# A change to a kernel

A Trainium2 kernel in Tile. Each change is traced through the code before it is run; then its result is given, and at the end why.

## The inputs

From the reference program:

~~~python
D_MODEL = 2048
BATCH = 1
SEQ = 1024
DEPTH = 1
D_MIX = D_MODEL
POOL_WIDTH = D_MIX // 2
N_POOL_GROUPS = 4
POOL_GROUP_WIDTH = POOL_WIDTH // N_POOL_GROUPS
POOL_WINDOWS = (2, 4, 8, 16)
ATTN_WIDTH = D_MIX - POOL_WIDTH
HEAD_DIM = 128
N_HEADS = ATTN_WIDTH // HEAD_DIM
N_KV_HEADS = 2
HEAD_GROUP = N_HEADS // N_KV_HEADS
IDX_HEADS = 16
IDX_DIM = 64
TOPK_MAX = 256
ATTN_BLOCK = 128
N_BUCKETS = 32
MAX_DISTANCE = 128
N_GROUPS = 4
EXPERTS_PER_GROUP = 8
N_EXPERTS = N_GROUPS * EXPERTS_PER_GROUP
TOPK_EXPERTS = 2
D_EXPERT = D_MODEL // 4
MOE_BLOCK = 128
EPS = 1e-6
NEG_INF = -1e30
P_IN = (POOL_WIDTH + N_HEADS * HEAD_DIM + 2 * N_KV_HEADS * HEAD_DIM
        + IDX_HEADS * IDX_DIM + IDX_DIM + IDX_HEADS)
kernel_name = "hybrid_pool_dsa_hmoe_block"
_drawn_inputs = setup_inputs
def setup_inputs(seed: int = 0) -> dict:
    key = jax.random.key(seed)
    ks = jax.random.split(key, 20)
    f32 = jnp.float32
    nrm = lambda k, shape, sc: jax.random.normal(k, shape, f32) * sc
    return {
        "x": nrm(ks[0], (BATCH, SEQ, D_MODEL), 1.0),
        "c": nrm(ks[1], (BATCH, D_MODEL), 1.0),
        "w_ada": nrm(ks[2], (DEPTH, D_MODEL, 6 * D_MODEL), 0.5 * D_MODEL ** -0.5),
        "b_ada": nrm(ks[3], (DEPTH, 6 * D_MODEL), 0.02),
        "g_mix": 1.0 + nrm(ks[4], (DEPTH, D_MODEL), 0.05),
        "w_in": nrm(ks[5], (DEPTH, D_MODEL, P_IN), D_MODEL ** -0.5),
        "w_pool": nrm(ks[6], (DEPTH, N_POOL_GROUPS, POOL_GROUP_WIDTH, POOL_GROUP_WIDTH), POOL_GROUP_WIDTH ** -0.5),
        "pool_scale": 1.0 + nrm(ks[7], (DEPTH, POOL_WIDTH), 0.1),
        "rel_bias": nrm(ks[8], (N_BUCKETS, N_HEADS), 0.5),
        "w_out": nrm(ks[9], (DEPTH, D_MIX, D_MODEL), D_MIX ** -0.5),
        "g_ffn": 1.0 + nrm(ks[10], (DEPTH, D_MODEL), 0.05),
        "w_group": nrm(ks[11], (DEPTH, D_MODEL, N_GROUPS), D_MODEL ** -0.5),
        "b_group": nrm(ks[12], (DEPTH, N_GROUPS), 0.01),
        "w_router": nrm(ks[13], (DEPTH, D_MODEL, N_EXPERTS), D_MODEL ** -0.5),
        "b_router": nrm(ks[14], (DEPTH, N_EXPERTS), 0.01),
        "w_gate": nrm(ks[15], (DEPTH, N_EXPERTS, D_MODEL, D_EXPERT), D_MODEL ** -0.5),
        "w_up": nrm(ks[16], (DEPTH, N_EXPERTS, D_MODEL, D_EXPERT), D_MODEL ** -0.5),
        "w_down": nrm(ks[17], (DEPTH, N_EXPERTS, D_EXPERT, D_MODEL), D_EXPERT ** -0.5),
        "g_final": 1.0 + nrm(ks[18], (D_MODEL,), 0.05),
    }
def setup_inputs(seed=0):
    import zlib
    import numpy as np
    out = dict(_drawn_inputs(seed))
    spreads = {}
    factors = {'g_mix': 3.957, 'rel_bias': 4.409, 'g_ffn': 3.101, 'b_group': 8.0, 'b_router': 8.0}
    for name, (base, spread) in spreads.items():
        noise = np.random.default_rng([zlib.crc32(name.encode()), seed]).standard_normal(out[name].shape)
        drawn = base * np.exp(spread * noise) if base else spread * noise
        out[name] = __import__('jax').numpy.asarray(drawn.astype(out[name].dtype))
    for name, factor in factors.items():
        out[name] = (out[name] * factor).astype(out[name].dtype)
    return out
~~~

## The kernel

This version passes the check below. Parts that the changes do not touch are left out, as marked.

~~~python
import math
from collections import deque
from contextlib import ExitStack
import concourse.bass as bass
import concourse.tile as tile
from concourse import mybir
from concourse._compat import with_exitstack
F32 = mybir.dt.float32
F32R = mybir.dt.float32r
BF16 = mybir.dt.bfloat16
I32 = mybir.dt.int32
AF = mybir.ActivationFunctionType
OP = mybir.AluOpType
AX = mybir.AxisListType
PSUM = bass.MemoryType.PSUM
DRAM = bass.MemoryType.DRAM
P = 128
D = 2048
KT = D // P
# ... lines 20 to 25 stand in the diff
DE = 512
EPS = 1e-6
NEG = -1e30
GONE = -3e38
C_U, C_Q, C_K, C_V, C_QI, C_KI = 0, 1024, 2048, 2304, 2560, 3584
WIN = (2, 4, 8, 16)
def t5_steps():
    out, nxt = [], 1
    for rel in range(16, 129):
        b = int(math.log(rel / 16) / math.log(8) * 16 + 1e-9)
        while nxt <= b and nxt <= 15:
            out.append(rel)
            nxt += 1
    return out
class Later:
    def __init__(self):
        self.q = deque()
    def add(self, cost, fn):
        self.q.append((cost, fn))
    def pump(self, ns):
        while self.q and ns > 0:
            c, fn = self.q.popleft()
            fn()
            if not isinstance(c, tuple):
                ns -= c
# ... lines 51 to 53 left out
    def drain(self):
        while self.q:
            self.q.popleft()[1]()
@with_exitstack
def hybrid_block(ctx, tc, x, c, w_ada, b_ada, g_mix, w_in, w_pool, pool_scale, rel_bias, w_out,
                 g_ffn, w_group, b_group, w_router, b_router, w_gate, w_up, w_down, g_final, out,
# ... lines 60 to 62 left out
    w_ada, b_ada, g_mix, w_in = w_ada[0], b_ada[0], g_mix[0], w_in[0]
    w_pool, pool_scale, w_out, g_ffn = w_pool[0], pool_scale[0], w_out[0], g_ffn[0]
    w_group, b_group, w_router, b_router = w_group[0], b_group[0], w_router[0], b_router[0]
    w_gate, w_up, w_down = w_gate[0], w_up[0], w_down[0]
    dbg = dbg or {}
    dram = ctx.enter_context(tc.tile_pool(name="dram", bufs=1, space=DRAM))
    def scratch(name, shape):
        return dbg[name] if name in dbg else dram.tile(shape, F32, name=name)
    qT_d = scratch("qT_d", [1024, S])
    yT_d = scratch("yT_d", [1024, S])
    oT_d = scratch("oT_d", [1024, S])
    kT_d = scratch("kT_d", [256, S])
# ... lines 75 to 80 stand in the diff
    rt = ctx.enter_context(tc.tile_pool(name="rt", bufs=1, side="right"))
    psum = ctx.enter_context(tc.tile_pool(name="psum", bufs=1, space=PSUM))
    def mm_ps():
        return psum.tile([P, 512], F32, name="mm", bufs=4)
    def tr_ps():
        return psum.tile([P, 512], F32, name="tr", bufs=4)
    def split(hi, lo, src):
        nc.scalar.copy(hi, src)
        nc.vector.tensor_sub(lo, src, hi.bitcast(F32))
    def mm3(o, a, b, first, last):
        nc.tensor.matmul(o, a[0], b[0], start=first, stop=False)
        nc.tensor.matmul(o, a[0], b[1], start=False, stop=False)
        nc.tensor.matmul(o, a[1], b[0], start=False, stop=last)
    ident = cst.tile([P, P], F32, name="ident")
    before = cst.tile([P, P], BF16, name="before")
    onesb = cst.tile([P, P], BF16, name="onesb")
    nc.vector.memset(onesb, 1.0)
    ones = cst.tile([P, 32], F32, name="ones")
    nc.vector.memset(ones, 1.0)
    pid = cst.tile([P, 1], F32, name="pid")
    nc.gpsimd.iota(pid, pattern=[[0, 1]], base=0, channel_multiplier=1,
                   allow_small_or_imprecise_dtypes=True)
# ... lines 103 to 111 left out
    cs = cst.tile([P, KT], F32, name="cs")
# ... lines 113 to 115 left out
    w_ada_v = w_ada.rearrange("(p k) n -> p k n", k=KT)
    a1 = cst.tile([P, KT], F32, name="a1")
    s1 = cst.tile([P, KT], F32, name="s1")
    psc = cst.tile([P, 8], F32, name="psc")
    later = Later()
    rows = Later()
    keep = ctx.enter_context(ExitStack())
    with ExitStack() as es:
        hp = es.enter_context(tc.tile_pool(name="hp", bufs=1))
        hTh = [hp.tile([P, S], F32R, name=f"hTh{k}") for k in range(KT)]
        xnT = [[hp.tile([P, 2, HT], F32, name="xnT", tag="ring", bufs=KT) for hf in range(2)] for k in range(KT // 2)]
        hTl = [[None, None] for _ in range(KT // 2)]
        def hl(k, hf):
            return hTl[k // 2][hf][:, k % 2, :]
        ev = es.enter_context(tc.tile_pool(name="ev", bufs=4))
        wst = es.enter_context(tc.tile_pool(name="wst", bufs=2))
        sm = es.enter_context(tc.tile_pool(name="sm", bufs=3))
        jp = wst.tile([P, P], I32, name="jp", tag="wraw")
        nc.gpsimd.iota(jp, pattern=[[1, P]], base=0, channel_multiplier=-1)
        nc.vector.tensor_scalar(ident, jp, 0.0, None, op0=OP.is_equal)
        nc.vector.tensor_scalar(before, jp, 0.0, None, op0=OP.is_gt)
        def evt():
            return ev.tile([P, 528], F32, name="ev")
        with ExitStack() as e0:
            st0 = e0.enter_context(tc.tile_pool(name="st0", bufs=1))
# ... lines 141 to 146 left out
            for t in range(NB):
# ... lines 148 to 159 left out
                for k2 in range(KT // 2):
# ... lines 161 to 164 left out
                    dst = xnT[k2][hf][:, :, tc_ * P:(tc_ + 1) * P]
# ... lines 166 to 180 left out
            for cw in (512, 512, 512, 256, 256):
# ... lines 182 to 185 left out
                for part in range(2):
                    c0 = (2048 if part == 0 else 0) + j0
                    pa = tr_ps()
                    for k0 in range(0, KT, kc):
                        wt = st0.tile([P, kc, cw], F32, name="wt", tag="wa", bufs=5)
# ... lines 191 to 204 left out
                nc.vector.scalar_tensor_tensor(a1[:, ks], t1[:, :nk], 1.0, gmx[:, ks], op0=OP.add, op1=OP.mult)
                nc.vector.tensor_add(s1[:, ks], cols[:, 4:4 + nk], bsh[:, ks])
                for k2 in range(k_done // 2, (k_done + nk) // 2):
                    for hf in range(2):
                        tk = slice(hf * HT, (hf + 1) * HT)
                        hs = []
                        for j in range(2):
                            k = k2 * 2 + j
                            h = evt()[:, :HT]
                            nc.vector.tensor_scalar(h, xnT[k2][hf][:, j, :], a1[:, k:k + 1], s1[:, k:k + 1],
                                                    op0=OP.mult, op1=OP.add)
                            hs.append(h)
                        hTl[k2][hf] = hp.tile([P, 2, HT], F32R, name="hTl", tag="ring", bufs=KT)
                        for j in range(2):
# ... lines 219 to 263 stand in the diff
            hi = wst.tile([P, nk, w], F32R, name="whi")
# ... lines 265 to 272 stand in the diff
                    tk = slice(hf * HT, (hf + 1) * HT)
# ... lines 274 to 281 stand in the diff
            def it():
                m8 = p2.tile([P, 8], F32, name="m8", bufs=2)
                nc.vector.max(m8, sc[b])
                nc.vector.match_replace(sc[b], m8, sc[b], GONE)
            def fin():
                nc.vector.tensor_scalar(sc[b], sc[b], -2e38, NEG, op0=OP.is_gt, op1=OP.mult)
            for _ in range(32):
# ... lines 289 to 296 stand in the diff
                nc.vector.memset(raw[:, :, 80:], 0.0)
                nc.sync.dma_start(raw[:, :, :80],
                                  w_in[k0 * P:(k0 + 8) * P, C_KI:C_KI + 80].rearrange("(k p) n -> p k n", p=P))
                hi = wst.tile([P, 8, P], F32R, name="whi")
                lo = wst.tile([P, 8, P], F32R, name="wlo")
                split(hi, lo, raw)
                for hf in range(2):
                    tk = slice(hf * HT, (hf + 1) * HT)
# ... lines 305 to 311 stand in the diff
                nc.scalar.copy(khs[64:128, tk], khs[0:64, tk].bitcast(F32))
                nc.scalar.copy(kls[64:128, tk], kls[0:64, tk].bitcast(F32))
                wr = evt()
                nc.scalar.mul(wr[0:16, :512], ps[hf][64:80, :], 1.0 / 32.0)
                pw = tr_ps()
# ... lines 317 to 395 stand in the diff
            nc.sync.dma_start(rb, rel_bias)
            nc.sync.dma_start(r31, bass.AP(tensor=rel_bias.tensor, offset=rel_bias.offset + 31 * NH,
                                           ap=[[0, 32], [1, NH]]))
            nc.gpsimd.iota(rl, pattern=[[-1, 384]], base=255, channel_multiplier=0,
                           allow_small_or_imprecise_dtypes=True)
            nc.vector.tensor_scalar(rl, rl, 0.0, None, op0=OP.max)
            nc.vector.tensor_scalar(bk, rl, 16.0, None, op0=OP.min)
            for th in t5_steps():
                nc.vector.scalar_tensor_tensor(bk, rl, float(th), bk, op0=OP.is_ge, op1=OP.add)
            nc.vector.tensor_scalar(bk, bk, pid[:32, :], None, op0=OP.is_equal)
            nc.vector.tensor_sub(rb, rb, r31)
            for h in range(NH):
                pb = tr_ps()
                nc.tensor.matmul(pb[:, :384], rb[:, h:h + 1].to_broadcast([32, P]), bk, start=True, stop=True)
# ... lines 410 to 445 stand in the diff
                            nc.gpsimd.iota(cn, pattern=[[1, 16]], base=1, channel_multiplier=0,
                                           allow_small_or_imprecise_dtypes=True)
# ... lines 448 to 467 stand in the diff
            nc.sync.dma_start(dbg["sc"][b * P:(b + 1) * P, :(b + 1) * P], sc[b])
        keep.close()
        return
    wo1 = ctx.enter_context(ExitStack())
    wp1 = wo1.enter_context(tc.tile_pool(name="wo1", bufs=1, reuse_waits="tile"))
    def out_chunk(k0, n4):
        raw = wp1.tile([P, 2, 512], F32, name="oraw", bufs=3)
        nc.sync.dma_start(raw, w_out[k0 * P:(k0 + 2) * P, n4 * 512:(n4 + 1) * 512].rearrange("(k p) n -> p k n", p=P))
        hi = wp1.tile([P, 2, 512], F32R, name="ohi", bufs=2)
        lo = wp1.tile([P, 2, 512], F32R, name="olo", bufs=2)
        split(hi, lo, raw)
        return hi, lo
    def load_mix(hf, k, pool):
        src = yT_d if k < 8 else oT_d
        mf = wp1.tile([P, HT], F32, name="mf", bufs=2)
        nc.sync.dma_start(mf, src[(k % 8) * P:(k % 8 + 1) * P, hf * HT:(hf + 1) * HT])
        h = pool.tile([P, HT], F32R, name=f"mh{k}")
        l = pool.tile([P, HT], F32R, name=f"ml{k}")
        split(h, l, mf)
        return h, l
    mix0 = {}
    with ExitStack() as es:
        at = es.enter_context(tc.tile_pool(name="at", bufs=1, reuse_waits="tile"))
        kTh = at.tile([P, 2, S], F32R, name="kTh")
        kTl = at.tile([P, 2, S], F32R, name="kTl")
        vh = at.tile([P, NB, 256], F32R, name="vh")
        vl = at.tile([P, NB, 256], F32R, name="vl")
        tb = at.tile([P, NH, 256], F32, name="tb")
# ... lines 496 to 505 stand in the diff
        def load_q(b):
            qf = at.tile([P, NH, P], F32, name="qf", bufs=1)
            qh = at.tile([P, NH, P], F32R, name="qh", bufs=2)
            ql = at.tile([P, NH, P], F32R, name="ql", bufs=2)
            nc.sync.dma_start(qf, qT_d[:, b * P:(b + 1) * P].rearrange("(h p) t -> p h t", p=P))
            split(qh, ql, qf)
            qs[b] = (qh, ql)
        def probs(b, g):
            later.drain_to(("topk", b))
# ... lines 515 to 517 left out
            pr = []
            for hh in range(4):
                h = g * 4 + hh
                mt = at.tile([P, 256], F32, name="mt", bufs=2)
                nc.gpsimd.tensor_add(mt[:, :n - n0], sc[b][:, n0:], tb[:, h, 256 - (n - n0):])
                L = at.tile([P, S], F32, name="L", bufs=8)
# ... lines 524 to 526 left out
                for c0 in range(0, n, 512):
                    w = min(512, n - c0)
                    ps = mm_ps()
# ... lines 530 to 543 left out
                else:
                    nc.vector.tensor_scalar_mul(L[:, :n], L[:, :n], st[:, 2:3])
                pr.append(L)
            return pr
        def weigh(b, g, pr):
            po = tr_ps()
            for s_ in range(b + 1):
                pt = tr_ps()
                for hh in range(4):
                    nc.tensor.transpose(pt[:, hh * P:(hh + 1) * P], pr[hh][:, s_ * P:(s_ + 1) * P], ident)
                ph = at.tile([P, 512], F32R, name="pTh", bufs=2)
                pl_ = at.tile([P, 512], F32R, name="pTl", bufs=2)
                split(ph, pl_, pt)
                gs = slice(g * P, (g + 1) * P)
                mm3(po, (vh[:, s_, gs], vl[:, s_, gs]), (ph, pl_), s_ == 0, s_ == b)
            oe = at.tile([P, 512], F32, name="oe", bufs=2)
# ... lines 560 to 565 stand in the diff
        load_kv(0)
        for h in range(NH):
            nc.sync.dma_start(tb[:, h, :], bass.AP(tensor=tb_d.tensor, offset=tb_d.offset + h * P * 384 + 127,
                                                   ap=[[383, P], [1, 256]]))
        for b, g in order:
            if g == 0 and b + 1 < NB:
                load_q(b + 1)
            if g == 0 and b == 1:
                load_kv(1)
# ... lines 575 to 580 stand in the diff
    keep.close()
    if dbg.get("stop") == "at":
        return
    def row_bc(t, src):
        nc.sync.dma_start(t, bass.AP(tensor=src.tensor, offset=src.offset, ap=[[0, P], [1, src.shape[-1]]]))
    oh = rt.tile([P, 2, NB, NE], F32, name="oh")
    gt = rt.tile([P, 2, NB], F32, name="gt")
    rk = rt.tile([P, 2, NB], F32, name="rk")
    cnt = rt.tile([P, NE], F32, name="cnt")
    sidx = rt.tile([P, NE], I32, name="sidx")
    sgat = rt.tile([P, NE], F32, name="sgat")
    with ExitStack() as es:
        wo = es.enter_context(tc.tile_pool(name="wo", bufs=1, reuse_waits="tile"))
        slot = wo.tile([P, P], F32, name="slot")
        nc.gpsimd.iota(slot, pattern=[[1, P]], base=0, channel_multiplier=0, allow_small_or_imprecise_dtypes=True)
# ... lines 596 to 614 stand in the diff
            nc.vector.tensor_reduce(tmp[:, n:n + 1], tmp[:, :n], axis=AX.X, op=OP.max)
            nc.vector.tensor_scalar(dst, tmp[:, :n], tmp[:, n:n + 1], None, op0=OP.is_equal)
# ... lines 617 to 623 stand in the diff
            g2 = wo.tile([P, D], F32, name="rw", bufs=2)
            row_bc(g2, g_ffn)
            nc.vector.scalar_tensor_tensor(a2, a2, 1.0, g2, op0=OP.add, op1=OP.mult)
        def router(t):
            rs = slice(t * P, (t + 1) * P)
            x1 = x1s.pop(t)
            nc.sync.dma_start(ya_d[rs, :], x1)
            ss = wo.tile([P, 2], F32, name="ss2", bufs=2)
            nc.vector.tensor_reduce(ss[:, 0:1], ssq[t], axis=AX.X, op=OP.add)
            rstd(ss[:, 1:2], ss[:, 0:1])
            h2 = wo.tile([P, D], F32, name="rw", bufs=2)
            hT = wo.tile([P, KT, P], F32, name="h2T", bufs=1)
# ... lines 636 to 642 stand in the diff
                    nc.tensor.transpose(pt[:, j * P:(j + 1) * P], h2[:, k * P:(k + 1) * P], ident)
                nc.scalar.copy(hT[:, k4 * 4:k4 * 4 + 4, :], pt.rearrange("p (a b) -> p a b", b=P))
            nc.sync.dma_start(h2_d[rs, :], h2)
            pl = tr_ps()
            for k in range(KT):
                nc.tensor.matmul(pl[:, :36], hT[:, k, :], wr[:, k, :], start=(k == 0), stop=(k == KT - 1))
            lg = wo.tile([P, 36], F32, name="lg", bufs=2)
            nc.vector.tensor_add(lg, pl[:, :36], br)
            if "lg" in dbg:
                nc.sync.dma_start(dbg["lg"][t * P:(t + 1) * P, :], lg)
            tm = wo.tile([P, NE + 1], F32, name="tm", bufs=2)
            o4 = wo.tile([P, 4], F32, name="o4", bufs=2)
            m = wo.tile([P, 8], F32, name="m", bufs=2)
            ex = wo.tile([P, 4], F32, name="ex", bufs=2)
            em = wo.tile([P, NE], F32, name="em", bufs=2)
            first_max(o4, lg[:, :4], tm, m[:, 0:1], 4)
            nc.vector.tensor_scalar(m[:, 1:2], m[:, 0:1], -1.0, None, op0=OP.mult)
            nc.scalar.activation(ex, lg[:, :4], AF.Exp, bias=m[:, 1:2], scale=1.0, accum_out=m[:, 2:3])
            nc.vector.tensor_scalar(o4, o4, 1.0, -NEG, op0=OP.subtract, op1=OP.mult)
            nc.vector.tensor_tensor(em.rearrange("p (g e) -> p g e", g=NG), lg[:, 4:].rearrange("p (g e) -> p g e", g=NG),
                                    o4[:, :, None].to_broadcast([P, NG, 8]), op=OP.add)
            first_max(oh[:, 0, t, :], em, tm, m[:, 3:4], NE)
            nc.vector.scalar_tensor_tensor(em, oh[:, 0, t, :], GONE, em, op0=OP.mult, op1=OP.add)
            first_max(oh[:, 1, t, :], em, tm, m[:, 4:5], NE)
            nc.vector.tensor_sub(m[:, 5:6], m[:, 4:5], m[:, 3:4])
            nc.scalar.activation(m[:, 5:6], m[:, 5:6], AF.Exp)
            nc.vector.scalar_tensor_tensor(m[:, 6:7], m[:, 5:6], 1.0, m[:, 2:3], op0=OP.add, op1=OP.mult)
            nc.vector.reciprocal(gt[:, 0, t:t + 1], m[:, 6:7])
# ... lines 671 to 681 stand in the diff
                        tt = slice(t * P, (t + 1) * P)
# ... lines 683 to 693 stand in the diff
                    ps = banks[n4]
                    accum(ps, n4, 8, KT)
                else:
                    ps = [mm_ps() for _ in range(4)]
                    accum(ps, n4, 0, KT)
                for t in range(4):
# ... lines 700 to 714 stand in the diff
        ptb = mm_ps()
        for t in range(NB):
            ab = wo.tile([P, NE], BF16, name=f"ab{t}")
            nc.vector.tensor_add(ab, oh[:, 0, t, :], oh[:, 1, t, :])
            av.append(ab)
            pp = tr_ps()
# ... lines 721 to 723 left out
            tok = wo.tile([P, 1], F32, name="tok", bufs=2)
            nc.vector.tensor_scalar(tok, pid, float(t * P - S), None, op0=OP.add)
            for j in range(2):
                scr = wo.tile([P, NE], F32, name="scr", bufs=2)
                nc.vector.scalar_tensor_tensor(scr, pp[:, :NE], 1.0, oh[:, j, t, :], op0=OP.mult, op1=OP.mult,
# ... lines 729 to 744 left out
        nc.vector.tensor_scalar(dmp, dmp, pid, float(S), op0=OP.mult, op1=OP.add)
# ... lines 746 to 751 left out
    def gather(mo, idx, fill=False):
# ... lines 753 to 769 left out
    def chunk(mo, src):
        raw = mo.tile([P, 4, 512], F32, name="raw", bufs=4)
        nc.sync.dma_start(raw, src)
        hi = mo.tile([P, 4, 512], F32R, name="hi", bufs=4)
        lo = mo.tile([P, 4, 512], F32R, name="lo", bufs=4)
        split(hi, lo, raw)
        return hi, lo
    def expert(mo, gt2, xh, xl, wg, wu, wd, idx, gate, nxt=None):
        pgu = []
        for w in (wg, wu):
            ps = mm_ps()
            for k0 in range(0, KT, 4):
                hi, lo = chunk(mo, w[k0 * P:(k0 + 4) * P, :].rearrange("(k p) n -> p k n", p=P))
# ... lines 783 to 798 left out
        py = [mm_ps() for _ in range(4)]
        for k in range(4):
            hi, lo = chunk(mo, wd[k * P:(k + 1) * P, :].rearrange("p (a n) -> p a n", n=512))
# ... lines 802 to 804 left out
        for n4 in range(4):
            ns = slice(n4 * 512, (n4 + 1) * 512)
# ... lines 807 to 810 left out
    with ExitStack() as es:
        mo = es.enter_context(tc.tile_pool(name="mo", bufs=1, reuse_waits="tile"))
# ... lines 813 to 818 left out
        for e in range(NE):
            nxt = (lambda e=e: gather(mo, sidx[:, e + 1:e + 2])) if e + 1 < NE else None
            xe = expert(mo, gt2, *xe, w_gate[e], w_up[e], w_down[e], sidx[:, e:e + 1], sgat[:, e:e + 1], nxt)
    NOV = 16
    with ExitStack() as es:
        ov = es.enter_context(tc.tile_pool(name="ov", bufs=1, reuse_waits="tile"))
        slot = ov.tile([P, P], F32, name="slot")
        nc.gpsimd.iota(slot, pattern=[[1, P]], base=0, channel_multiplier=0, allow_small_or_imprecise_dtypes=True)
        nb = ov.tile([P, NE], F32, name="nb")
        nc.vector.tensor_scalar(nb, cnt, float(P), None, op0=OP.is_gt)
# ... lines 829 to 845 left out
        nc.gpsimd.iota(ei, pattern=[[1, NE]], base=0, channel_multiplier=0, allow_small_or_imprecise_dtypes=True)
        nc.gpsimd.iota(od, pattern=[[1, NOV]], base=0, channel_multiplier=0, allow_small_or_imprecise_dtypes=True)
# ... lines 848 to 853 left out
        nc.vector.tensor_scalar(oj, oj, 1.0, float(P), op0=OP.add, op1=OP.mult)
# ... lines 855 to 857 left out
        with tc.For_i(0, nov, 1) as it:
            with ExitStack() as e2:
                lp = e2.enter_context(tc.tile_pool(name="lp", bufs=1))
# ... lines 861 to 884 left out
                ix = lp.tile([P, 1], I32, name="oix")
# ... lines 886 to 894 left out
    with ExitStack() as es:
        fn = es.enter_context(tc.tile_pool(name="fn", bufs=1, reuse_waits="tile"))
        gf = fn.tile([P, D], F32, name="gf")
        row_bc(gf, g_final)
        for t in range(NB):
            rows = slice(t * P, (t + 1) * P)
# ... lines 901 to 911 left out
def kernel(**inputs):
# ... lines 913 to 919 left out
    for name in _INS:
        a = _np.ascontiguousarray(inputs[name])
        arrays[f"in_{name}_dram"] = a
        args.append(nc.dram_tensor(f"in_{name}_dram", a.shape, _mybir.dt.from_np(a.dtype), kind="ExternalInput").ap())
    for i, (shape, dtype) in enumerate(_OUTS):
        dt = _mybir.dt.from_np(_np.dtype(dtype))
        args.append(nc.dram_tensor(f"out_{i}_dram", shape, dt, kind="ExternalOutput").ap())
# ... lines 927 to 930 left out
~~~

## The check

Each version is built for the chip and then run in the instruction-level simulator with its race detector on. The run must end, and the outputs must be finite and agree with the reference within bounds. A version can fail by a data race, a semaphore race, a deadlock, NaN or inf, wrong values, a read of memory that it has not written, or a refusal by the build. The simulator fills memory that was never written with NaN and refuses most reads of bytes that still belong to an earlier tile. Tile gives a tile its slot at its first write; tiles of one tag take their slots in the order in which the code first writes them, while other ready work may be reordered; a deadlock over slots is found when the kernel is built.

## Change 1, to the kernel above

~~~diff
--- before.py
+++ after.py
@@ -20,6 +20,7 @@
 S = 1024
 HT = 512
 NB = S // P
+PUMP, PUMP2 = 4, 12
 NH = 8
 NE = 32
 NG = 4
@@ -75,6 +76,7 @@
     v_d = scratch("v_d", [S, 256])
     tb_d = scratch("tb_d", [NH, P * 384])
     row_d = scratch("row_d", [4, D])
+    acc_d = scratch("acc_d", [4 * P, D])
     h2_d = scratch("h2_d", [S, D])
     ya_d = scratch("ya_d", [S + P, D])
     cst = ctx.enter_context(tc.tile_pool(name="cst", bufs=1))
@@ -219,45 +221,39 @@
                             split(hTh[k2 * 2 + j][:, tk], hTl[k2][hf][:, j, :], hs[j])
                 k_done += nk
         p2 = keep.enter_context(tc.tile_pool(name="p2", bufs=1, side="right", reuse_waits="tile"))
-        khs = p2.tile([P, S], F32R, name="khs")
-        kls = p2.tile([P, S], F32R, name="kls")
-        wi = p2.tile([P, NB, 16], F32, name="wi")
         sc = [p2.tile([P, (b + 1) * P], F32, name=f"sc{b}") for b in range(NB)]
-        def ada_row(queue, pool, r, tmp, cost):
-            acc = {}
-            def step(n4, k):
-                c0 = (r + 2) * D + n4 * 512
-                if k == 0:
-                    acc["a"] = pool.tile([P, 512], F32, name="adacc", bufs=2)
-                wt = pool.tile([P, 512], F32, name="adw", bufs=2)
-                nc.scalar.dma_start(wt, w_ada_v[:, k, c0:c0 + 512])
-                if k == 0:
-                    nc.scalar.mul(acc["a"], wt, cs[:, 0:1])
-                else:
-                    pr = pool.tile([P, 512], F32, name="adp", bufs=2)
-                    nc.scalar.mul(pr, wt, cs[:, k:k + 1])
-                    nc.gpsimd.tensor_add(acc["a"], acc["a"], pr)
-            def fin(n4, a):
-                c0 = (r + 2) * D + n4 * 512
-                pa = tr_ps()
-                nc.tensor.matmul(pa[:32, :], ones, a, start=True, stop=True)
-                ro, br = tmp(), tmp()
-                nc.sync.dma_start(br[0:1, :512], b_ada[c0:c0 + 512].rearrange("(o n) -> o n", o=1))
-                nc.vector.tensor_add(ro[0:1, :512], pa[0:1, :], br[0:1, :512])
-                nc.sync.dma_start(row_d[r:r + 1, n4 * 512:(n4 + 1) * 512], ro[0:1, :512])
-            hold = {}
-            def run(n4, k):
-                step(n4, k)
-                if k == KT - 1:
-                    hold[n4] = acc["a"]
-            def run_fin(n4):
-                fin(n4, hold.pop(n4))
-            for n4 in range(4):
-                for k in range(KT):
-                    queue.add(cost, lambda n4=n4, k=k: run(n4, k))
-                    if n4 and k == 11:
-                        queue.add(0, lambda n4=n4: run_fin(n4 - 1))
-            queue.add(0, lambda: run_fin(3))
+        ad = es.enter_context(tc.tile_pool(name="ad", bufs=1, reuse_waits="tile"))
+        W = 256
+        steps = [(r, n, k) for r in range(4) for n in range(D // W) for k in range(KT)]
+        adw, adp, acc = {}, {}, {}
+        def ada_load(i):
+            r, n, k = steps[i]
+            adw[i] = ad.tile([P, W], F32, name="adw", bufs=3)
+            tc.keep_in_program_order(
+                nc.sync.dma_start(adw[i], w_ada_v[:, k, (r + 2) * D + n * W:(r + 2) * D + (n + 1) * W]))
+        def ada_mul(i):
+            r, n, k = steps[i]
+            if k == 0:
+                acc[r, n] = ad.tile([P, W], F32, name="adacc", bufs=2)
+                dst = acc[r, n]
+            else:
+                dst = adp[i] = ad.tile([P, W], F32, name="adp", bufs=3)
+            nc.scalar.mul(dst, adw.pop(i), cs[:, k:k + 1])
+        def ada_add(i):
+            r, n, k = steps[i]
+            if k:
+                nc.gpsimd.tensor_add(acc[r, n], acc[r, n], adp.pop(i))
+            if k == KT - 1:
+                nc.sync.dma_start(acc_d[r * P:(r + 1) * P, n * W:(n + 1) * W], acc.pop((r, n)))
+        def ada(i):
+            if i < len(steps):
+                ada_load(i)
+            if 0 <= i - 2 < len(steps):
+                ada_mul(i - 2)
+            if 0 <= i - 4 < len(steps):
+                ada_add(i - 4)
+        for i in range(len(steps) + 4):
+            rows.add(1, lambda i=i: ada(i))
         def load_w(col0, k0, nk, w):
             raw = wst.tile([P, nk, w], F32, name="wraw")
             nc.sync.dma_start(raw, w_in[k0 * P:(k0 + nk) * P, col0:col0 + w].rearrange("(k p) n -> p k n", p=P))
@@ -265,8 +261,9 @@
             lo = wst.tile([P, nk, w], F32R, name="wlo")
             split(hi, lo, raw)
             return hi, lo
-        def col(col0):
+        def col(col0, per_chunk, fill=()):
             ps = [mm_ps(), mm_ps()]
+            done = 0
             for k0 in range(0, KT, 8):
                 hi, lo = load_w(col0, k0, 8, P)
                 for hf in range(2):
@@ -274,8 +271,12 @@
                     for k in range(8):
                         mm3(ps[hf], (hi[:, k, :], lo[:, k, :]), (hTh[k0 + k][:, tk], hl(k0 + k, hf)),
                             k0 + k == 0, k0 + k == KT - 1)
+                        at = k0 // 8 * 16 + hf * 8 + k + 1
+                        while done < len(fill) * at // 32:
+                            fill[done]()
+                            done += 1
                 later.pump(7000)
-                rows.pump(8)
+                rows.pump(per_chunk)
             return ps
         def topk(b):
             n = (b + 1) * P
@@ -289,8 +290,12 @@
                 later.add(2 * (n + 60) / 0.96, it)
             later.add(n / 1.9 + 60, fin)
             later.add(("topk", b), lambda: None)
-        with ExitStack() as e1:
+        e1 = ExitStack()
+        with e1:
             ix = e1.enter_context(tc.tile_pool(name="ix", bufs=1, reuse_waits="tile"))
+            khs = ix.tile([P, S], F32R, name="khs")
+            kls = ix.tile([P, S], F32R, name="kls")
+            wi = ix.tile([P, NB, 16], F32, name="wi")
             ps = [mm_ps(), mm_ps()]
             for k0 in range(0, KT, 8):
                 raw = wst.tile([P, 8, P], F32, name="wraw")
@@ -305,7 +310,7 @@
                     for k in range(8):
                         mm3(ps[hf], (hi[:, k, :], lo[:, k, :]), (hTh[k0 + k][:, tk], hl(k0 + k, hf)),
                             k0 + k == 0, k0 + k == KT - 1)
-            nxt = col(C_QI)
+            nxt = col(C_QI, PUMP)
             for hf in range(2):
                 tk = slice(hf * HT, (hf + 1) * HT)
                 split(khs[0:64, tk], kls[0:64, tk], ps[hf][0:64, :])
@@ -317,79 +322,6 @@
                 for t in range(4):
                     nc.tensor.transpose(pw[:, t * 16:(t + 1) * 16], wr[0:16, t * P:(t + 1) * P], ident[:16, :16])
                 nc.vector.tensor_copy(wi[:, hf * 4:hf * 4 + 4, :], pw[:, :64].rearrange("p (a b) -> p a b", b=16))
-            for m in range(8):
-                ps = nxt
-                for a in range(2):
-                    h = m * 2 + a
-                    r0 = a * 64
-                    hs, ls = slice(r0, r0 + 64), slice(64 - r0, 128 - r0)
-                    for hf in range(2):
-                        pq = ps[hf]
-                        stk = ix.tile([P, HT], F32R, name="stk", bufs=2)
-                        nc.scalar.copy(stk[hs, :], pq[hs, :])
-                        nc.vector.tensor_sub(stk[ls, :], pq[hs, :], stk[hs, :].bitcast(F32))
-                        for t in range(4):
-                            b = hf * 4 + t
-                            n = (b + 1) * P
-                            for c0 in range(0, n, 512):
-                                w = min(512, n - c0)
-                                pd = tr_ps()
-                                nc.tensor.matmul(pd[:, :w], stk[:, t * P:(t + 1) * P], khs[:, c0:c0 + w],
-                                                 start=True, stop=False)
-                                nc.tensor.matmul(pd[:, :w], stk[:, t * P:(t + 1) * P], kls[:, c0:c0 + w],
-                                                 start=False, stop=True)
-                                rl = evt()
-                                nc.scalar.activation(rl[:, :w], pd[:, :w], AF.Relu)
-                                if h == 0:
-                                    nc.vector.tensor_scalar_mul(sc[b][:, c0:c0 + w], rl[:, :w], wi[:, b, 0:1])
-                                else:
-                                    nc.vector.scalar_tensor_tensor(
-                                        sc[b][:, c0:c0 + w], rl[:, :w], wi[:, b, h:h + 1],
-                                        sc[b][:, c0:c0 + w], op0=OP.mult, op1=OP.add)
-                if m < 7:
-                    nxt = col(C_QI + (m + 1) * P)
-            for b in range(NB):
-                dg = sc[b][:, b * P:(b + 1) * P]
-                nc.gpsimd.affine_select(dg, dg, pattern=[[-1, P]], compare_op=OP.is_ge, fill=NEG,
-                                        base=0, channel_multiplier=1)
-                if b >= 2:
-                    topk(b)
-                else:
-                    nc.vector.tensor_scalar(sc[b], sc[b], -1e29, NEG, op0=OP.is_lt, op1=OP.mult)
-            for r in (0, 1, 2):
-                ada_row(rows, ix, r, evt, 1)
-            for h in range(NH):
-                ps = col(C_Q + h * P)
-                for hf in range(2):
-                    e = evt()
-                    nc.scalar.mul(e[:, :HT], ps[hf], float(P) ** -0.5)
-                    nc.sync.dma_start(qT_d[h * P:(h + 1) * P, hf * HT:(hf + 1) * HT], e[:, :HT])
-            for g in range(2):
-                ps = col(C_K + g * P)
-                for hf in range(2):
-                    e = evt()
-                    nc.scalar.copy(e[:, :HT], ps[hf])
-                    nc.sync.dma_start(kT_d[g * P:(g + 1) * P, hf * HT:(hf + 1) * HT], e[:, :HT])
-            for hf in range(2):
-                ps = [mm_ps() for _ in range(4)]
-                for k0 in range(0, KT, 4):
-                    hi, lo = load_w(C_V, k0, 4, 256)
-                    for t in range(4):
-                        ts = slice(hf * HT + t * P, hf * HT + (t + 1) * P)
-                        for k in range(4):
-                            mm3(ps[t][:, :256], (hTh[k0 + k][:, ts], hl(k0 + k, hf)[:, t * P:(t + 1) * P]),
-                                (hi[:, k, :], lo[:, k, :]),
-                                k0 + k == 0, k0 + k == KT - 1)
-                    later.pump(3700)
-                    rows.pump(4)
-                for t in range(0, 4, 2):
-                    e = evt()
-                    for i in range(2):
-                        nc.scalar.copy(e[:, i * 256:(i + 1) * 256], ps[t + i][:, :256])
-                    r0 = hf * HT + t * P
-                    nc.sync.dma_start(v_d[r0:r0 + 256, :].rearrange("(a p) n -> p a n", p=P),
-                                      e[:, :512].rearrange("p (a n) -> p a n", n=256))
-            rows.drain()
             bk, rl = evt()[:32, :384], evt()[:32, :384]
             rb = ix.tile([32, NH], F32, name="rb")
             r31 = ix.tile([32, NH], F32, name="r31")
@@ -410,36 +342,125 @@
                 e = evt()
                 nc.scalar.copy(e[:, :384], pb[:, :384])
                 nc.sync.dma_start(tb_d[h].rearrange("(q j) -> q j", j=384), e[:, :384])
+            def score(m, ps):
+                held = {}
+                def stack(a, hf):
+                    r0 = a * 64
+                    hs, ls = slice(r0, r0 + 64), slice(64 - r0, 128 - r0)
+                    stk = held[a, hf] = ix.tile([P, HT], F32R, name="stk", bufs=4)
+                    nc.scalar.copy(stk[hs, :], ps[hf][hs, :])
+                    nc.vector.tensor_sub(stk[ls, :], ps[hf][hs, :], stk[hs, :].bitcast(F32))
+                def piece(a, b, c0, w):
+                    h, tt = m * 2 + a, slice(b % 4 * P, (b % 4 + 1) * P)
+                    stk = held[a, b // 4]
+                    pd = tr_ps()
+                    nc.tensor.matmul(pd[:, :w], stk[:, tt], khs[:, c0:c0 + w], start=True, stop=False)
+                    nc.tensor.matmul(pd[:, :w], stk[:, tt], kls[:, c0:c0 + w], start=False, stop=True)
+                    rl = evt()
+                    nc.scalar.activation(rl[:, :w], pd[:, :w], AF.Relu)
+                    if h == 0:
+                        nc.vector.tensor_scalar_mul(sc[b][:, c0:c0 + w], rl[:, :w], wi[:, b, 0:1])
+                    else:
+                        nc.vector.scalar_tensor_tensor(sc[b][:, c0:c0 + w], rl[:, :w], wi[:, b, h:h + 1],
+                                                       sc[b][:, c0:c0 + w], op0=OP.mult, op1=OP.add)
+                todo = []
+                for a in range(2):
+                    for hf in range(2):
+                        lead = [lambda a=a, hf=hf: stack(a, hf)]
+                        at = max(0, len(todo) - 3)
+                        todo[at:at] = lead
+                        for b in range(hf * 4, hf * 4 + 4):
+                            for c0 in range(0, (b + 1) * P, 512):
+                                todo.append(lambda a=a, b=b, c0=c0: piece(a, b, c0, min(512, (b + 1) * P - c0)))
+                return todo
+            for m in range(8):
+                fill = score(m, nxt)
+                if m < 7:
+                    nxt = col(C_QI + (m + 1) * P, PUMP, fill)
+                else:
+                    for f in fill:
+                        f()
+            for b in range(NB):
+                dg = sc[b][:, b * P:(b + 1) * P]
+                nc.gpsimd.affine_select(dg, dg, pattern=[[-1, P]], compare_op=OP.is_ge, fill=NEG,
+                                        base=0, channel_multiplier=1)
+                if b >= 2:
+                    topk(b)
+                else:
+                    nc.vector.tensor_scalar(sc[b], sc[b], -1e29, NEG, op0=OP.is_lt, op1=OP.mult)
         with ExitStack() as e1:
             pl = e1.enter_context(tc.tile_pool(name="pl", bufs=1, reuse_waits="tile"))
-            for g in (3, 2, 1, 0):
+            def query(h):
+                ps = col(C_Q + h * P, PUMP2)
+                for hf in range(2):
+                    e = evt()
+                    nc.scalar.mul(e[:, :HT], ps[hf], float(P) ** -0.5)
+                    nc.sync.dma_start(qT_d[h * P:(h + 1) * P, hf * HT:(hf + 1) * HT], e[:, :HT])
+            def key(g):
+                ps = col(C_K + g * P, PUMP2)
+                for hf in range(2):
+                    e = evt()
+                    nc.scalar.copy(e[:, :HT], ps[hf])
+                    nc.sync.dma_start(kT_d[g * P:(g + 1) * P, hf * HT:(hf + 1) * HT], e[:, :HT])
+            def value(hf):
+                ps = [mm_ps() for _ in range(4)]
+                for k0 in range(0, KT, 4):
+                    hi, lo = load_w(C_V, k0, 4, 256)
+                    for t in range(4):
+                        ts = slice(hf * HT + t * P, hf * HT + (t + 1) * P)
+                        for k in range(4):
+                            mm3(ps[t][:, :256], (hTh[k0 + k][:, ts], hl(k0 + k, hf)[:, t * P:(t + 1) * P]),
+                                (hi[:, k, :], lo[:, k, :]), k0 + k == 0, k0 + k == KT - 1)
+                    later.pump(3500)
+                    rows.pump(PUMP2 // 2)
+                for t in range(0, 4, 2):
+                    e = evt()
+                    for i in range(2):
+                        nc.scalar.copy(e[:, i * 256:(i + 1) * 256], ps[t + i][:, :256])
+                    r0 = hf * HT + t * P
+                    nc.sync.dma_start(v_d[r0:r0 + 256, :].rearrange("(a p) n -> p a n", p=P),
+                                      e[:, :512].rearrange("p (a n) -> p a n", n=256))
+            def pool(g, between):
                 w = WIN[g]
-                ps = [col(C_U + g * 256 + i * P) for i in range(2)]
+                ps = [col(C_U + g * 256 + i * P, PUMP2) for i in range(2)]
                 wp = evt()[:, :512].rearrange("p (k n) -> p k n", k=2)
                 wph = pl.tile([P, 2, 256], F32R, name="wph")
                 wpl = pl.tile([P, 2, 256], F32R, name="wpl")
                 nc.sync.dma_start(wp, w_pool[g].rearrange("(k p) n -> p k n", p=P))
                 split(wph, wpl, wp)
+                zs = [None, None]
                 for hf in range(2):
                     tk = slice(hf * HT, (hf + 1) * HT)
-                    ph = []
+                    us = []
                     for i in range(2):
-                        u = pl.tile([P, 16 + HT], F32, name="u", bufs=2)
+                        uh = pl.tile([P, HT], F32R, name=f"uh{i}")
+                        ul = pl.tile([P, HT], F32R, name=f"ul{i}")
+                        split(uh, ul, ps[i][hf])
+                        us.append((uh, ul))
+                    if between:
+                        between.pop(0)()
+                    for i in range(2):
+                        py = tr_ps()
+                        for k in range(2):
+                            ds_ = slice(i * P, (i + 1) * P)
+                            mm3(py, (wph[:, k, ds_], wpl[:, k, ds_]), us[k], k == 0, k == 1)
+                        m = g * 2 + i
+                        z = pl.tile([P, 16 + HT], F32, name=f"z{i}")
                         if hf == 0:
-                            nc.gpsimd.memset(u[:, :16], 0.0)
+                            nc.gpsimd.memset(z[:, :16], 0.0)
                         else:
-                            nc.vector.tensor_copy(u[:, :16], ps[i][0][:, HT - 16:])
-                        nc.scalar.copy(u[:, 16:], ps[i][hf])
-                        s0 = u
-                        d = 1
+                            nc.gpsimd.tensor_copy(z[:, :16], zs[i][:, HT:])
+                        nc.scalar.mul(z[:, 16:], py, psc[:, m:m + 1])
+                        zs[i] = z
+                        s0, d = z, 1
                         while d < w:
                             sn = evt()
                             l0 = 16 - w + 2 * d
                             nc.gpsimd.tensor_add(sn[:, l0:], s0[:, l0:], s0[:, l0 - d:16 + HT - d])
                             s0 = sn
                             d *= 2
-                        pf = evt()[:, :HT]
-                        nc.vector.scalar_tensor_tensor(pf, s0[:, 16:], 1.0 / w, u[:, 16:], op0=OP.mult,
+                        e = evt()[:, :HT]
+                        nc.vector.scalar_tensor_tensor(e, s0[:, 16:], 1.0 / w, z[:, 16:], op0=OP.mult,
                                                        op1=OP.subtract)
                         if hf == 0:
                             cn = sm.tile([P, 16], F32, name="cn")
@@ -448,20 +469,17 @@
                             nc.vector.tensor_scalar(cn, cn, float(w), None, op0=OP.min)
                             nc.vector.reciprocal(cn, cn)
                             nc.vector.tensor_mul(cn, cn, s0[:, 16:32])
-                            nc.vector.tensor_sub(pf[:, :16], cn, u[:, 16:32])
-                        pfh = pl.tile([P, HT], F32R, name=f"pfh{i}")
-                        pfl = pl.tile([P, HT], F32R, name=f"pfl{i}")
-                        split(pfh, pfl, pf)
-                        ph.append((pfh, pfl))
-                    for i in range(2):
-                        py = tr_ps()
-                        for k in range(2):
-                            ds_ = slice(i * P, (i + 1) * P)
-                            mm3(py, (wph[:, k, ds_], wpl[:, k, ds_]), ph[k], k == 0, k == 1)
-                        e = evt()[:, :HT]
-                        m = g * 2 + i
-                        nc.scalar.mul(e, py, psc[:, m:m + 1])
+                            nc.vector.tensor_sub(e[:, :16], cn, z[:, 16:32])
                         nc.sync.dma_start(yT_d[m * P:(m + 1) * P, tk], e)
+            key(0)
+            value(0)
+            value(1)
+            pool(3, [lambda: query(0), lambda: query(1)])
+            pool(2, [lambda: query(2), lambda: query(3)])
+            pool(1, [lambda: query(4), lambda: query(5)])
+            pool(0, [lambda: query(6), lambda: query(7)])
+            key(1)
+            rows.drain()
     if dbg.get("stop") == "ip":
         later.drain()
         for b in range(NB):
@@ -496,10 +514,10 @@
         def load_kv(hf):
             cs_ = slice(hf * HT, (hf + 1) * HT)
             ts = slice(hf * 4, hf * 4 + 4)
-            kf = at.tile([P, 2, HT], F32, name="kf", tag="qf", bufs=1)
+            kf = at.tile([P, 2, HT], F32, name="kf", tag="L", bufs=8)
             nc.sync.dma_start(kf, kT_d[:, cs_].rearrange("(g p) t -> p g t", p=P))
             split(kTh[:, :, cs_], kTl[:, :, cs_], kf)
-            vf = at.tile([P, 4, 256], F32, name="vf", tag="qf", bufs=1)
+            vf = at.tile([P, 4, 256], F32, name="vf", tag="L", bufs=8)
             nc.sync.dma_start(vf, v_d[cs_, :].rearrange("(t p) n -> p t n", p=P))
             split(vh[:, ts, :], vl[:, ts, :], vf)
         qs = {}
@@ -560,6 +578,19 @@
             nc.scalar.copy(oe, po)
             nc.sync.dma_start(oT_d[g * 512:(g + 1) * 512, b * P:(b + 1) * P].rearrange("(h p) t -> p h t", p=P),
                               oe.rearrange("p (h t) -> p h t", t=P))
+        def row(r):
+            for n2 in range(2):
+                a = at.tile([P, S], F32, name="L", bufs=8)
+                nc.sync.dma_start(a, acc_d[r * P:(r + 1) * P, n2 * S:(n2 + 1) * S])
+                ro = at.tile([P, S], F32, name="L", bufs=8)
+                c0 = (r + 2) * D + n2 * S
+                nc.sync.dma_start(ro[0:1, :], b_ada[c0:c0 + S].rearrange("(o n) -> o n", o=1))
+                for i in range(2):
+                    ns = slice(i * 512, (i + 1) * 512)
+                    pa = tr_ps()
+                    nc.tensor.matmul(pa[:32, :], ones, a[:, ns], start=True, stop=True)
+                    nc.vector.tensor_add(ro[0:1, ns], ro[0:1, ns], pa[0:1, :])
+                nc.sync.dma_start(row_d[r:r + 1, n2 * S:(n2 + 1) * S], ro[0:1, :])
         order = [(b, g) for b in range(NB) for g in range(2)]
         prev = None
         load_q(0)
@@ -575,6 +606,8 @@
             pr = probs(b, g)
             if prev:
                 weigh(*prev)
+            if g == 1 and b < 4:
+                row(b)
             later.pump(8000)
             prev = (b, g, pr)
         weigh(*prev)
@@ -596,19 +629,10 @@
         gt1 = wo.tile([P, D], F32, name="gt1")
         a2 = wo.tile([P, D], F32, name="a2")
         sh2 = wo.tile([P, D], F32, name="sh2")
-        row_bc(gt1, row_d[0])
         wr = wo.tile([P, KT, 36], F32, name="wr")
         br = wo.tile([P, 36], F32, name="br")
-        nc.sync.dma_start(wr[:, :, :4], w_group.rearrange("(k p) n -> p k n", p=P))
-        nc.sync.dma_start(wr[:, :, 4:], w_router.rearrange("(k p) n -> p k n", p=P))
-        row_bc(br[:, :4], b_group)
-        row_bc(br[:, 4:], b_router)
         nm = wo.tile([P, NE], F32, name="nm")
         nc.gpsimd.iota(nm, pattern=[[-1, NE]], base=NE, channel_multiplier=0, allow_small_or_imprecise_dtypes=True)
-        zt = wo.tile([P, 512], F32, name="we", bufs=3)
-        nc.vector.memset(zt, 0.0)
-        for n4 in range(4):
-            nc.sync.dma_start(ya_d[S:, n4 * 512:(n4 + 1) * 512], zt)
         def first_max(dst, val, tmp, m, n):
             nc.vector.tensor_reduce(m, val, axis=AX.X, op=OP.max)
             nc.vector.scalar_tensor_tensor(tmp[:, :n], val, m, nm[:, NE - n:], op0=OP.is_equal, op1=OP.mult)
@@ -617,7 +641,6 @@
         x1s, ssq = {}, {}
         def wot():
             return wo.tile([P, 512], F32, name="we", bufs=3)
-        ada_row(rows, wo, 3, wot, 1)
         def mod_rows():
             row_bc(sh2, row_d[1])
             row_bc(a2, row_d[2])
@@ -636,7 +659,7 @@
             for k4 in range(4):
                 ns = slice(k4 * 512, (k4 + 1) * 512)
                 nc.vector.scalar_tensor_tensor(h2[:, ns], x1[:, ns], ss[:, 1:2], a2[:, ns], op0=OP.mult, op1=OP.mult)
-                nc.vector.tensor_add(h2[:, ns], h2[:, ns], sh2[:, ns])
+                nc.gpsimd.tensor_add(h2[:, ns], h2[:, ns], sh2[:, ns])
                 pt = tr_ps()
                 for j in range(4):
                     k = k4 * 4 + j
@@ -671,11 +694,9 @@
             nc.vector.tensor_mul(gt[:, 1, t:t + 1], gt[:, 0, t:t + 1], m[:, 5:6])
         for hf in range(2):
             mix = [load_mix(hf, k, wp1 if k < 8 else wo) for k in range(KT)]
-            for t in range(hf * 4, hf * 4 + 4):
-                x1s[t] = wo.tile([P, D], F32, name="x1", bufs=4)
-                nc.sync.dma_start(x1s[t], x[t * P:(t + 1) * P, :])
-                ssq[t] = wo.tile([P, 4], F32, name="ssq", bufs=8)
             def accum(ps, n4, k_from, k_to):
+                if k_to == KT:
+                    k_to -= 4
                 for k0 in range(k_from, k_to, 2):
                     hi, lo = out_chunk(k0, n4)
                     for t in range(4):
@@ -683,11 +704,23 @@
                         for k in (k0, k0 + 1):
                             mm3(ps[t], (mix[k][0][:, tt], mix[k][1][:, tt]), (hi[:, k - k0, :], lo[:, k - k0, :]),
                                 k == 0, k == KT - 1)
-                    if hf == 1:
-                        rows.pump(2)
+                if k_to == KT - 4:
+                    cks = [out_chunk(k0, n4) for k0 in (KT - 4, KT - 2)]
+                    for t in range(4):
+                        tt = slice(t * P, (t + 1) * P)
+                        for k in range(KT - 4, KT):
+                            hi, lo = cks[(k - KT + 4) // 2]
+                            mm3(ps[t], (mix[k][0][:, tt], mix[k][1][:, tt]), (hi[:, k % 2, :], lo[:, k % 2, :]),
+                                False, k == KT - 1)
             banks = [[(tr_ps if n4 % 2 else mm_ps)() for _ in range(4)] for n4 in range(2 if hf == 0 else 0)]
             for n4 in range(len(banks)):
                 accum(banks[n4], n4, 0, 8)
+                if n4 == 0:
+                    row_bc(gt1, row_d[0])
+            for t in range(hf * 4, hf * 4 + 4):
+                x1s[t] = wo.tile([P, D], F32, name="x1", bufs=4)
+                nc.sync.dma_start(x1s[t], x[t * P:(t + 1) * P, :])
+                ssq[t] = wo.tile([P, 4], F32, name="ssq", bufs=8)
             for n4 in range(4):
                 ns = slice(n4 * 512, (n4 + 1) * 512)
                 if n4 < len(banks):
@@ -700,15 +733,23 @@
                     T = hf * 4 + t
                     e = wo.tile([P, 512], F32, name="we", bufs=3)
                     nc.vector.tensor_mul(e, ps[t], gt1[:, ns])
-                    nc.gpsimd.tensor_add(x1s[T][:, ns], x1s[T][:, ns], e)
+                    (nc.vector if T > 3 and n4 == 3 else nc.gpsimd).tensor_add(x1s[T][:, ns], x1s[T][:, ns], e)
                     e2_ = wo.tile([P, 512], F32, name="we", bufs=3)
                     nc.scalar.activation(e2_, x1s[T][:, ns], AF.Square, accum_out=ssq[T][:, n4:n4 + 1])
                 if hf == 1 and n4 < 1:
                     mod_rows()
                     for t in range(4):
                         router(t)
+            if hf == 0:
+                zt = wo.tile([P, 512], F32, name="we", bufs=3)
+                nc.vector.memset(zt, 0.0)
+                for n4 in range(4):
+                    nc.sync.dma_start(ya_d[S:, n4 * 512:(n4 + 1) * 512], zt)
+                nc.sync.dma_start(wr[:, :, :4], w_group.rearrange("(k p) n -> p k n", p=P))
+                nc.sync.dma_start(wr[:, :, 4:], w_router.rearrange("(k p) n -> p k n", p=P))
+                row_bc(br[:, :4], b_group)
+                row_bc(br[:, 4:], b_router)
             if hf == 1:
-                rows.drain()
                 for t in range(4, 8):
                     router(t)
         av = []
~~~

### Trace

1. Hunks in order.
   - Constants `PUMP, PUMP2`; DRAM `acc_d` [512, 2048].
   - `khs`, `kls`, `wi` leave `p2`; new pool `ad` (adw 3, adp 3, adacc 2, 1 KiB each); 516 `rows` entries.
   - `col` gains `per_chunk` and `fill`.
   - `ix` takes `khs`, `kls`, `wi`; `stk` goes to 4 slots; the score loop becomes `score` closures; the bias table moves earlier.
   - `pl` gains query, key, value, and a rewritten `pool` with tags uh0/1, ul0/1, z0/1.
   - `kf`, `vf` move to tag "L"; new `row(r)` reads `acc_d` and writes `row_d`.
   - Output stage: loads moved, `h2` add on GpSimd, last four k-tiles of `accum` regrouped.

2. Space. The old p2 gave 8.5 KiB to khs/kls/wi, and old ix gave stk 4 plus ad* 12 KiB: 24.5 KiB. The new ad is 8 KiB and ix is 8.5 + 8 KiB: 24.5 KiB. In `pl`, pfh/pfl (8 KiB) become uh/ul (8 KiB), and two u become two z (2112 bytes each). During `pl`, 8 KiB for `ad` replaces 8.5 KiB. No growth.

3. `ada` rotation: can a slot be wanted too early? Trip i does load(i), mul(i-2), add(i-4). For i=3, `adw` needs the slot of step 0, whose mul was coded at trip 2. `adp` of step 4 (trip 6) needs that of step 1 (add at trip 5). `adacc` for n=2 (step 32) needs n=0, finished at step 15. At i=515, add(511) runs and stores. Pumps: 8 QI columns × 8 = 64, 18 columns × 24 = 432, values 8 × 6 = 48, making 544 ≥ 516. Every accumulator is stored, and `rows.drain()` backs that up.

4. `fill`: per `a`, there is one stack and 4 pieces for hf=0, one stack and 8 pieces for hf=1, so 14; 28 in all. At `at` = 32, `28 * 32 // 32` is 28, so for m < 7 all run inside `col`. The second stack is inserted at `len(todo) - 3`, still before its own pieces. `stk` needs 4 slots per m and has 4. PSUM "mm": the previous two banks plus two new ones make 4. `khs`/`kls` are written after the first `col(C_QI, PUMP)`, before any piece. In order.

5. Bias table: `bk` holds one of four "ev" slots while eight `e` tiles pass through the others. Moving the block changes no live range, and slots come from a free pool, not a fixed rotation.

6. `pool(g, between)`: is there a bank for the query in the middle? `ps` holds four "mm" banks. At hf=0 the splits read `ps[0][0]` and `ps[1][0]`, which then have no later reader, so two banks are free for `col` in `query`. At hf=1 the other two free likewise. The chain `s0`, `sn`, `e` needs at most three "ev" tiles at once. This part closes.

7. `pool`, tag z0, run by hand for g=3. `pl` is opened with `bufs=1`, and `z = pl.tile([P, 16 + HT], F32, name=f"z{i}")` gives no `bufs` of its own. Tags therefore have one slot each.
   - hf=0, i=0: tile A of z0 is first written by `nc.gpsimd.memset(z[:, :16], 0.0)`, then by `nc.scalar.mul(z[:, 16:], ...)`; `zs[0] = z` keeps it.
   - hf=0, i=1: the same for z1.
   - hf=1, i=0: `pl.tile` makes tile B of z0. Its first write is `nc.gpsimd.tensor_copy(z[:, :16], zs[i][:, HT:])`, whose source is tile A, columns 512 to 527.

8. Question: can B get a slot at that write? B takes a slot at its first write, which is this copy. The only z0 slot belongs to A until every access to A is finished, and the copy is itself an access to A. So the copy must wait for a release that waits for the copy.
   Could other work move ahead and break this? The second write of B, `nc.scalar.mul(z[:, 16:], py, ...)`, is coded after the copy and offers no way to release A, because A's last reader remains the copy. Could z0 and z1 share two slots? The names differ, as `uh{i}` and `hTh{k}` do elsewhere; if one "z" tag were used, a single slot would make the case worse. In the old code, `u` had `bufs=2` and the copied history came from `ps[i][0]`, a PSUM tile of another tag, so no such self-dependence existed. The new `between` calls do not touch z. Nothing closes it: the wait is certain on every schedule.

9. The operands of that copy are legal in themselves: SBUF to SBUF on GpSimd, FP32. The Trainium skill states that GpSimd cannot touch PSUM, and no new GpSimd operand here lies in PSUM.

10. "L" slots in attention: `probs` holds 4, the previous probabilities hold 4 until `weigh`. `row(b)` is coded after `weigh(*prev)`, so it uses the 4 released slots; its tiles depend on no later code. At b=1, `kf` and `vf` need slots from `row(0)`, which complete first, and their splits precede `probs(1, 0)`. All eight `acc_d` halves were written in the earlier phase, and `row_d[0..3]` are all written before `row_bc(gt1, row_d[0])`. `ro[0:1, :]` is loaded whole before the add.

11. Output stage: the `accum` tail holds two `ohi`/`olo` pairs, with two slots each, and `k == KT - 1` still ends each chain. `x1s` is loaded before its first add; `zt`, `wr` and `br` are written in hf=0 before the routers of hf=1. `h2` and `sh2` on GpSimd are SBUF. No further fault is visible.

12. Ranking: the only fault found is z0 in one slot with its predecessor read by its own first write. It is independent of timing and is met when slots are given out, before any simulation. The forecast is a slot deadlock, found by the build. The remaining doubt is whether the builder treats a tile's last reader and the next tile's first writer, being one instruction, as satisfiable; the stated slot rule speaks against it.

Verdict before the run: it deadlocks (chance of passing: 7 in 100).

### Result

The version deadlocked.

~~~text
DeadlockException: Deadlock detected!
Tile z0_5964 (needed by I-5965, InstTensorCopy from kernel.py::452) is waiting for a slot of tag 'z0' (without tag= or offset=, a tile's tag is its name) of pool 'pl' (bufs=1); all of that tag's slots are held by z0_5636.
Tile z1_5985 (needed by I-5986, InstTensorCopy from kernel.py::452) is waiting for a slot of tag 'z1' (without tag= or offset=, a tile's tag is its name) of pool 'pl' (bufs=1); all of that tag's slots are held by z1_5663.
Tile cn_7984 (needed by I-7985, InstIota from kernel.py::467) is waiting for a slot of tag 'cn' (without tag= or offset=, a tile's tag is its name) of pool 'sm' (bufs=3); all of that tag's slots are held by cn_6818, cn_6843, cn_7961.
Tile uh0_6850 (needed by I-6852, InstTensorCopy from kernel.py::90) is waiting for a slot of tag 'uh0' (without tag= or offset=, a tile's tag is its name) of pool 'pl' (bufs=1); all of that tag's slots are held by uh0_6526.
Tile uh1_6854 (needed by I-6856, InstTensorCopy from kernel.py::90) is waiting for a slot of tag 'uh1' (without tag= or offset=, a tile's tag is its name) of pool 'pl' (bufs=1); all of that tag's slots are held by uh1_6530.
Tile mm_6858 (needed by I-6866, InstMatmult from kernel.py::93) is waiting for a slot of tag 'mm' (without tag= or offset=, a tile's tag is its name) of pool 'psum' (bufs=4); all of that tag's slots are held by mm_6000, mm_6261, mm_6534, mm_6535.
Tile whi_7166 (needed by I-7168, InstTensorCopy from kernel.py::90) is waiting for a slot of tag 'whi' (without tag= or offset=, a tile's tag is its name) of pool 'wst' (bufs=2); all of that tag's slots are held by whi_6862, whi_6991.
Tile wraw_7419 (needed by I-7420, InstDMACopy from kernel.py::259) is waiting for a slot of tag 'wraw' (without tag= or offset=, a tile's tag is its name) of pool 'wst' (bufs=2); all of that tag's slots are held by wraw_7164, wraw_7292.
[cut]
~~~

## Trying a fix

Steps 7 and 8 found this fault: z0_5964 waits at I-5965, the history copy, for the one z0 slot held by z0_5636, which that copy reads; z1_5985 and z1_5663 match. A 16-column carry tile breaks the loop without a second 2112-byte slot per tag.

~~~diff
--- before.py
+++ after.py
@@ -450,7 +450,9 @@
                             nc.gpsimd.memset(z[:, :16], 0.0)
                         else:
-                            nc.gpsimd.tensor_copy(z[:, :16], zs[i][:, HT:])
+                            nc.gpsimd.tensor_copy(z[:, :16], zs[i])
                         nc.scalar.mul(z[:, 16:], py, psc[:, m:m + 1])
-                        zs[i] = z
+                        if hf == 0:
+                            zs[i] = pl.tile([P, 16], F32, name=f"zc{i}")
+                            nc.gpsimd.tensor_copy(zs[i], z[:, HT:])
                         s0, d = z, 1
                         while d < w:
~~~

The carry tile saves columns 512 to 527 during hf=0, so the first z tile can be released before the hf=1 tile is written. Each carry has its own tag, and its next write comes after the earlier read. The two tiles add 128 bytes to `pl`, whose total stays below that of `ix`, so the peak should not grow. The other printed waits look like followers. A fault in the cut part, or wrong values hidden until now, remains the main risk. Chance of passing: 85 in 100.

The patched version passed the check.

The pass confirms that breaking the read of the old z tile by the new tile's first write removes the deadlock; the patched version was not run on a chip. It cures the fault. It gives up no part of the change, but adds one small GpSimd copy for each `i` at hf=0, and with one slot the two halves' z tiles still cannot overlap. Two slots on the z tags would also break the slot deadlock, but they need more space than this kernel has left; that was not run.

## Why change 1 failed

The rule that decides the case is the one under "The check": a tile gets its slot at its first write. With one slot to a tag, that write must not read the tag's previous tile. Before the change, `u` had two slots and its history came from `ps[i][0]`, a PSUM tile of another tag.

On a chip. The build stops while the instructions are being ordered, so no program exists and nothing reaches a chip.

The trace in hindsight. Steps 7 and 8 decided it, and they hold. The message settles the doubt in step 12 about one instruction being last reader and first writer: the builder does not treat it as satisfiable.

Step 2's main sum was recounted: 8 + 8.5 + 8 = 24.5 KiB on the new side and 8.5 + 4 + 12 = 24.5 KiB on the old, with the two small bias tiles left out. The patched version adds 128 bytes per partition to `pl`, which stays smaller than `ix`.

With the deadlock removed, the check found no further fault in the parts that steps 3 to 6, 10 and 11 went through.

To carry over. When a carried value moves into a tile whose tag has one slot, check whether the next tile's first write reads the previous tile of that same tag; if so, the slot can never come free for it. The same holds when the old tile's last access depends on the write. With more slots it holds when none of the tiles in them can be released before that write.
